# A change to a kernel

A Trainium2 kernel in Tile. Each change is traced through the code before it is run; then its result is given, and at the end why.

## The inputs

From the reference program:

~~~python
D_MODEL = 1024
BATCH = 1
SEQ = 256
DEPTH = 2
GRID_W = 64
CTX_LEN = 256
D_CONV = 512
CONV_K = 31
D_SSD = 512
SSD_HEADDIM = 64
SSD_HEADS = D_SSD // SSD_HEADDIM
SSD_GROUPS = 2
SSD_STATE = 128
SSD_CONV_K = 5
SSD_CHUNK = 128
D_BC = SSD_GROUPS * SSD_STATE
D_XBC = D_SSD + 2 * D_BC
D_MIX = D_CONV + D_SSD
D_IN = 2 * D_CONV + D_SSD + D_XBC + 2 * SSD_HEADS
MOE_GROUPS = 4
MOE_PER_GROUP = 4
N_EXPERTS = MOE_GROUPS * MOE_PER_GROUP
MOE_TOPK = 2
EXPERT_FF = 256
RMS_EPS = 1e-6
LN_EPS = 1e-5
DEPTH_2 = 4
CHUNK = 64
N_MIXERS = 3
EPS = 1e-6
N_FOX = (DEPTH_2 + 2) // 3
N_S5 = (DEPTH_2 + 1) // 3
N_POOL = DEPTH_2 // 3
FOX_HEADS = 16
FOX_HEAD_DIM = D_MODEL // FOX_HEADS
Q_BLOCK = 128
FOX_IN = 3 * D_MODEL + FOX_HEADS
FORGET_BIAS_CENTER = 3.0
S5_GROUP = 16
S5_GROUPS = D_MODEL // S5_GROUP
S5_STATE = 64
S5_DT_MIN = 1e-3
S5_DT_MAX = 1e-1
POOL_WINDOWS = (2, 4, 8, 16)
POOL_GROUPS = len(POOL_WINDOWS)
POOL_WIDTH = D_MODEL // POOL_GROUPS
F32 = jnp.float32
def setup_inputs(seed=0):
    out = dict(first_inputs(seed))
    for name, value in second_inputs(seed + 1).items():
        if name != "x":
            out[name + "_2"] = value
    return out
def setup_inputs(seed=0):
    import zlib
    import numpy as np
    out = dict(_drawn_inputs(seed))
    spreads = {}
    factors = {'g_mix': 3.019,
     'conv_ln_g': 5.606,
     'conv_ln_b': 5.427,
     'ssd_conv_b': 7.797,
     'd_skip': 64.0,
     'ssd_norm_g': 8.363,
     'b_router_group': 39.857,
     'b_router_expert': 27.828,
     's5_a_re_2': 64.0,
     's5_b_re_2': 2.92,
     's5_b_im_2': 2.849,
     's5_c_re_2': 2.9,
     's5_c_im_2': 2.858,
     'pool_b_2': 8.0,
     'g_ffn': 4.906,
     'conv_b': 2.727}
    for name, (base, spread) in spreads.items():
        noise = np.random.default_rng([zlib.crc32(name.encode()), seed]).standard_normal(out[name].shape)
        drawn = base * np.exp(spread * noise) if base else spread * noise
        out[name] = jnp.asarray(drawn.astype(out[name].dtype))
    for name, factor in factors.items():
        out[name] = (out[name] * factor).astype(out[name].dtype)
    return out
~~~

## The kernel

This version passes the check below. Parts that the changes do not touch are left out, as marked.

~~~python
from contextlib import ExitStack
import concourse.bass as bass
import concourse.tile as tile
from concourse import mybir
from concourse._compat import with_exitstack
F32 = mybir.dt.float32
F32R = mybir.dt.float32r
I32 = mybir.dt.int32
BF16 = mybir.dt.bfloat16
AF = mybir.ActivationFunctionType
ALU = mybir.AluOpType
AX = mybir.AxisListType
PSUM = bass.MemoryType.PSUM
P = 128
D = 1024
KC = D // P
T = 256
# ... lines 18 to 22 left out
N_EXP = 16
class Net:
    def __init__(self, ctx, tc, inp, out):
        self.ctx, self.tc, self.nc, self.i, self.out = ctx, tc, tc.nc, inp, out
        self.cp = ctx.enter_context(tc.tile_pool(name="consts", bufs=1))
# ... lines 28 to 30 left out
    def mm(self, out, a, b, start, stop):
        return self.nc.tensor.matmul(out, a, b, start=start, stop=stop, skip_group_check=True)
    def mm3(self, out, wh, wl, xh, xl, start, stop):
        self.mm(out, wh, xh, start, False)
        self.mm(out, wh, xl, False, False)
        self.mm(out, wl, xh, False, stop)
    def split(self, hi, lo, src, lo_eng=None):
        self.nc.scalar.activation(hi, src, AF.Copy)
        (lo_eng or self.nc.vector).tensor_tensor(lo, src, hi.bitcast(F32), op=ALU.subtract)
# ... lines 40 to 46 left out
    def piece(self, src, shape, lo_eng=None, pool=None):
        p, n = pool or (self.wp, self.wbufs[1])
        wh = p.tile([P] + shape, F32R, name="wh", tag="wh", bufs=n)
        wl = p.tile([P] + shape, F32R, name="wl", tag="wl", bufs=n)
        self.split(wh, wl, src, lo_eng)
        return wh, wl
    def consts(self):
# ... lines 54 to 88 left out
        self.pick = self.cp.tile([P, 16], F32R, name="pick")
# ... lines 90 to 93 left out
    def rstd(self, r, ps, n, eps=0):
        self.nc.scalar.activation(r, ps, AF.Sqrt, bias=self.eps[:, eps:eps + 1], scale=1.0 / n)
# ... lines 96 to 99 left out
    def block1(self):
        nc, tc, i = self.nc, self.tc, self.i
        with ExitStack() as c1:
            self.c1p = c1.enter_context(tc.tile_pool(name="consts1", bufs=1))
# ... lines 104 to 108 left out
            self.A = [self.c1p.tile([P, 2, KC, 2], F32, name=f"A{l}") for l in range(2)]
# ... lines 110 to 115 left out
            for l in range(2):
                with ExitStack() as c2:
                    self.tmp = c2.enter_context(tc.tile_pool(name="tmp", bufs=1))
                    self.pm = c2.enter_context(tc.tile_pool(name="pm", bufs=8, space=PSUM))
# ... lines 120 to 150 left out
        with self.tc.high_priority(offset=-60):
# ... lines 152 to 158 left out
        r, at = {}, 0
# ... lines 160 to 166 left out
    def ada(self, l):
        nc, i = self.nc, self.i
        w = i["w_ada"][l].rearrange("(k p) n -> p k n", p=P)
        AD, A, rows = self.AD[l], self.A[l], self.adar
# ... lines 171 to 177 left out
        def turn(b, a0, a1):
            pv = self.PV[l]
            pt = self.pm.tile([P, 4, P], F32, name="adat", tag=self.mmtag)
            for j in range(4):
                nc.tensor.transpose(pt[:, j], rows[:, j], self.ident)
            pt = pt.rearrange("p j (a r) -> p a j r", r=32)
            o = AD[:, 16 * b:16 * b + 16].rearrange("p (a j) s -> p a j s", j=4)
            for a in range(a0, a1):
                nc.vector.tensor_tensor(o[:, a], pt[:, a, :, 0:2], pv["b_ada"][:, 16 * b + 4 * a:16 * b + 4 * a + 4, None].to_broadcast([P, 4, 2]), op=ALU.add)
            if l == 0:
                nc.vector.tensor_tensor(o, o, pt[:, :, :, 2:4], op=ALU.add)
            if b != 1 and a0 == 0:
                n, at, gn = (0, 8, "g_mix") if b == 0 else (1, 32, "g_ffn")
                nc.vector.scalar_tensor_tensor(A[:, n], AD[:, at:at + 8], 1.0, pv[gn][:, :, None].to_broadcast([P, 8, 2]),
                                               op0=ALU.add, op1=ALU.mult)
# ... lines 193 to 261 left out
    def mixer(self, l):
        nc, i = self.nc, self.i
        last = l == 1
        NS = 1 if last else 2
        NX = T * NS
# ... lines 267 to 284 left out
        bc = lambda t: t[:, None, :].to_broadcast([P, 4, 16])
# ... lines 286 to 291 left out
        nc.vector.tensor_tensor(dta, dt, bc(a), op=ALU.mult)
# ... lines 293 to 352 left out
        ws, ps = {}, {}
# ... lines 354 to 388 left out
    def softplus(self, out, x, shape, pool=None):
# ... lines 390 to 463 left out
    def conv_norm(self, l, cz, NX):
        nc, pv = self.nc, self.PV[l]
        t = lambda n: self.tmp.tile([P, NX], F32, name=n, tag="t2", bufs=self.t2b)
        pm = self.pm.tile([P, NX], F32, name="mu", tag="mm")
# ... lines 468 to 470 left out
        nc.scalar.activation(mu, pm, AF.Copy, scale=1.0 / 512)
# ... lines 472 to 474 left out
        ps = self.pm.tile([P, NX], F32, name="ssq", tag="mm")
# ... lines 476 to 483 left out
        self.rstd(r, ps, 512, eps=1)
# ... lines 485 to 490 left out
    def decays(self, dta, NS):
        nc, tmp, pm = self.nc, self.tmp, self.pm
# ... lines 493 to 497 left out
        for s in range(NS):
# ... lines 499 to 501 left out
            rows.append(tmp.tile([P, 2, 2, P], F32R, name="rt", tag="rt", bufs=2))
# ... lines 503 to 528 left out
    def ssd(self, l, xbc, xdt, cz, dt, dta, rows, NS, ssq, conv, cnorm):
        nc, pv, tmp, pm = self.nc, self.PV[l], self.tmp, self.pm
# ... lines 531 to 533 left out
        st = self.b16("st", F32)
# ... lines 535 to 538 left out
        def states():
            pw = pm.tile([P, 2, 16], F32, name="pw", tag="mm")
            self.mm(pw[:, 0, 0:8], self.GT, dta[:, 2, 0:8], True, False)
            self.mm(pw[:, 0, 0:8], self.ones, dta[:, 3, 0:8], False, False)
            self.mm(pw[:, 1, 0:8], self.GT, dta[:, 3, 0:8], False, False)
            self.mm(pw[:, 0, 8:16], self.LT, dta[:, 2, 8:16], False, False)
            self.mm(pw[:, 1, 8:16], self.LT, dta[:, 3, 8:16], False, False)
            self.mm(pw[:, 1, 8:16], self.ones, dta[:, 2, 8:16], False, True)
            wst = tmp.tile([P, 2, 16], F32, name="wst")
            nc.scalar.activation(wst, pw, AF.Exp)
            nc.vector.tensor_tensor(wst, wst, dt[:, 2:4], op=ALU.mult)
            yield
            for j in (2, 3):
                pt = pm.tile([P, 512], F32, name="ptx", tag="mm")
                js = slice(j * P, j * P + P)
                for c in range(4):
                    nc.tensor.transpose(pt[:, c * P:c * P + P], xbc[:, c, js], self.ident)
                for d in range(2):
                    nc.vector.tensor_tensor(hd(xw[:, j - 2, d]), hd(pt), wst[:, j - 2, 8 * d:8 * d + 8, None].to_broadcast([P, 8, 64]), op=ALU.mult)
                pb = pm.tile([P, 2, P], F32, name="ptb", tag="mm")
                for g in range(2):
                    nc.tensor.transpose(pb[:, g], xbc[:, 4 + g, js], self.ident)
                nc.scalar.activation(bt[:, j - 2], pb, AF.Copy)
                yield
            for d in range(2):
                ph = pm.tile([P, 512], F32, name="ph", tag="mm")
                for g in range(2):
                    gs = slice(g * T, g * T + T)
                    for j in range(2):
                        self.mm(ph[:, gs], bt[:, j, g], xw[:, j, d, gs], j == 0 and g == 0, j == 1)
                nc.scalar.activation(h0[:, d], ph, AF.Copy)
                yield
# ... lines 571 to 619 left out
                pys[s, c] = pm.tile([P, T], F32, name="py", tag="mm")
# ... lines 621 to 631 left out
        live, n, before = [], 0, states()
        todo = [(s, c, e) for s in reversed(range(NS)) for c in range(4) for e in range(2)]
        half = len(todo) // 2
        sums = []
        while todo or live or later:
            if todo:
                live.insert(0, head(n, *todo.pop(0)))
            live = [g for g in live if next(g, self) is not self]
# ... lines 640 to 659 left out
        for _ in cnorm:
# ... lines 661 to 676 left out
    def moe0(self, cap):
        nc, tc = self.nc, self.tc
        NS, NT, TC = 2, 2 * T, 4
        with ExitStack() as c2:
# ... lines 681 to 742 left out
            for e in range(N_EXP + 1):
                if e < N_EXP:
# ... lines 745 to 760 left out
                    gh, gl = self.gathered(xy[:, e % 2], gt[:, e % 2], cap, pe)
                    _, sidx, wcol, _, _ = self.slot[e // 4]
# ... lines 763 to 821 left out
    def moe1(self, cap):
        nc, tc = self.nc, self.tc
        NT, TC, G = T, 2, 4
        with ExitStack() as c2, ExitStack() as c3:
# ... lines 826 to 832 left out
                def tile(shape, dt, name, tag=None, bufs=1):
                    tag = tag or name
                    if tag == "ph":
                        tag, bufs = "gu", 2
                    return (pa if tag in ("gu", "py") else pb).tile(shape, dt, name=name, tag=tag, bufs=bufs)
# ... lines 838 to 901 left out
            for e in range(N_EXP + 1):
                if e < N_EXP:
                    g, n = divmod(e, G)
                    if n == 0 and g < 3:
                        onehot()
                        gts.append(tmp.tile([P, 2, KC, G * cap], F32R, name="gt", tag="gt", bufs=2))
                    if e < 12:
                        _, sidx, wcol, _, _ = self.slot[g]
# ... lines 910 to 920 left out
                if e == 13:
                    c3.close()
                    pc = c2.enter_context(tc.tile_pool(name="pacc", bufs=1, space=PSUM))
                    banks = [pc.tile([P, 2, T], F32, name=f"acc{m}") for m in range(KC // 2)]
# ... lines 925 to 945 left out
    def tail(self, acc, part, tmp, pe):
        nc, V = self.nc, self.V
# ... lines 948 to 965 left out
        nc.scalar.activation(r, self.rs1, AF.Copy, scale=EPS)
# ... lines 967 to 974 left out
        self.nc.scalar.activation(h, src, AF.Copy, scale=wcol)
# ... lines 976 to 985 left out
    def gathered(self, t, o, cap, pe):
        nc = self.nc
        gh, gl = o[:, 0], o[:, 1]
# ... lines 989 to 996 left out
    def expert(self, xh, xl, n, ws, tmp, pe, put, rare=None, early=None, ahead=False):
# ... lines 998 to 1005 left out
        bank = dict(tag="px", bufs=self.pxb) if rare else {}
        gu = pe.tile([P, 2, 256], F32, name="gu", **(bank or dict(tag="gu", bufs=2)))
        rs, ready = early or [None, None], {}
        half = lambda q, b: part(ws[q][:, 4 * b:4 * b + 4], [4, 256], None if rare else rs[q][:, 4 * b:4 * b + 4])
        for q in range(2):
            if rare is None and rs[q] is None:
                rs[q] = self.raw(ws[q], KC, 256)
            for b in range(2):
                wh, wl = ready.pop((q, b), None) or half(q, b)
                for kk in range(4):
# ... lines 1016 to 1018 left out
                    self.mm(gu[:n, q], xl[:, k], wh[:, kk], False, k == KC - 1)
# ... lines 1020 to 1023 left out
        hid = tmp.tile([P, 256], F32, name="hid", tag="hid" if rare is None else "t2", bufs=2 if rare is None else self.t2b)
# ... lines 1025 to 1027 left out
        ph = pe.tile([P, 2, P], F32, name="ph", **(bank or dict(tag="ph", bufs=1)))
# ... lines 1029 to 1032 left out
        self.split(hh[:, :, :n], hl[:, :, :n], ph[:, :, :n])
        yield
        rd = None if rare else self.raw(ws[2], 2, D)
        py = pe.tile([P, 2, 512], F32, name="py", bufs=1)
        for q in range(2):
            qs = slice(512 * q, 512 * q + 512)
            wh, wl = part(ws[2][:, :, qs], [2, 512], None if rare else rd[:, :, qs])
            for f in range(2):
                self.mm(py[:n, q], hh[:, f, :n], wh[:, f], f == 0, False)
                self.mm(py[:n, q], hh[:, f, :n], wl[:, f], False, False)
                self.mm(py[:n, q], hl[:, f, :n], wh[:, f], False, f == 1)
            put(py, q)
    def spare(self, t, ws):
        rs = [t[:, q] for q in range(2)]
        for r, w in zip(rs, ws):
            self.nc.sync.dma_start(r, w)
        return rs
    def first_max(self, v, n, tmp, shape):
        nc = self.nc
        m = tmp.tile([P] + shape[:-1], F32, name=n + "m")
        o = tmp.tile([P] + shape, F32, name=n + "o")
        o1 = tmp.tile([P] + shape[:-1], F32, name=n + "1")
        wide = (slice(None),) * len(shape) + (None,)
        b = lambda t: t[wide].to_broadcast([P] + shape)
        desc = self.desc[(slice(None),) + (None,) * (len(shape) - 1)]
        nc.vector.tensor_reduce(m, v, axis=AX.X, op=ALU.max)
        nc.vector.tensor_tensor(o, v, b(m), op=ALU.is_equal)
        nc.vector.tensor_tensor(o, o, desc.to_broadcast([P] + shape), op=ALU.mult)
# ... lines 1061 to 1063 left out
    def router_weights(self, l):
# ... lines 1065 to 1067 left out
        self.split(wrs[:, :, 0:20], wrs[:, :, 20:40], wr)
        self.router = wrs, self.PV[l]["br"]
    def routed(self, l, NS, f, rows, tmp, pr, nf, xs):
# ... lines 1071 to 1078 left out
        def each(k, xh, xl):
# ... lines 1080 to 1086 left out
        self.mod = self.modulated(l, 1, NS, f, each, xs)
        pl = self.turned(pl, 20, TC, pr, tmp, "ph")
        lg = tmp.tile([P, TC, 20], F32, name="lg")
        nc.vector.tensor_tensor(lg, pl[:, :, 0:20], br[:, None, :].to_broadcast([P, TC, 20]), op=ALU.add)
        nc.vector.tensor_tensor(lg, lg, pl[:, :, 20:40], op=ALU.add)
        return lg
    def route(self, TC, lg, tmp, pr):
# ... lines 1094 to 1097 left out
        b16 = lambda t: t[:, :, :, None].to_broadcast([P, TC, 4, 4])
# ... lines 1099 to 1102 left out
        rest = t16("p2")
        nc.vector.scalar_tensor_tensor(rest, o1, -1e30, e, op0=ALU.mult, op1=ALU.add)
        _, o2 = self.first_max(rest, "u", tmp, [TC, 4, 4])
# ... lines 1106 to 1118 left out
        def weights():
            ge, gs = t4("ge"), tmp.tile([P, TC], F32, name="gs")
            tt(ge, g, gm[:, :, None].to_broadcast([P, TC, 4]), ALU.subtract)
# ... lines 1122 to 1125 left out
            tt(ee, e, b16(m1), ALU.subtract)
# ... lines 1127 to 1134 left out
            tt(es, es, gs[:, :, None].to_broadcast([P, TC, 4]), ALU.mult)
            tt(comb, ee, b16(es), ALU.mult)
        return place, f16(comb), f16(kk), weights
    def slots(self, cap, TC, r, tmp, pr):
# ... lines 1139 to 1141 left out
        G = N_EXP // 4
# ... lines 1143 to 1146 left out
        nc.gpsimd.tensor_copy(c[:, :, :, 1], ip[:, :, None].to_broadcast([P, TC, N_EXP]))
# ... lines 1148 to 1155 left out
        for g in range(4):
            gs = slice(G * g, G * g + G)
            oh = tmp.tile([P, TC, G, cap], BF16, name="oh")
            ohr = oh if TC > 2 else tmp.tile([P, TC, G, cap], F32R, name="ohr", bufs=2)
            for j in range(TC):
                nc.vector.tensor_tensor(ohr[:, j], place[:, j, gs, None].to_broadcast([P, G, cap]),
                                        slf[:, None, :cap].to_broadcast([P, G, cap]), op=ALU.is_equal)
            if TC == 2:
                nc.scalar.activation(oh, ohr, AF.Copy)
# ... lines 1165 to 1174 left out
            picked(slice(0, 4))
# ... lines 1176 to 1184 left out
            self.slot.append((gidx, sidx, wcol, ohr, at))
            if g == 0:
                yield
                weights()
                rest = tmp.tile([P, TC, N_EXP], F32, name="rest", tag="t2", bufs=self.t2b)
                nc.vector.tensor_copy(c[:, :, :, 4], comb)
                nc.vector.tensor_tensor(rest, comb, c[:, :, :, 4], op=ALU.subtract)
                nc.vector.tensor_copy(c[:, :, :, 5], rest)
                nc.vector.tensor_tensor(rest, rest, c[:, :, :, 5], op=ALU.subtract)
                nc.vector.tensor_copy(c[:, :, :, 6], rest)
            picked(slice(4, 7))
# ... lines 1196 to 1198 left out
    def overflow(self, cap, TC, r, tmp, pr):
        nc = self.nc
        place, comb, kk, _ = r
# ... lines 1202 to 1210 left out
        cnt = tmp.tile([P, 1], I32, name="cnt")
        nc.vector.tensor_copy(cnt, pn)
        row = tmp.tile([P, TC], I32, name="ovi")
        nc.gpsimd.iota(row, pattern=[[2 * P, TC]], base=0, channel_multiplier=2)
        nc.vector.tensor_tensor(r, kk, row[:, :, None].to_broadcast([P, TC, N_EXP]), op=ALU.add)
        nc.vector.scalar_tensor_tensor(r, r, float(-FAR), o, op0=ALU.add, op1=ALU.mult)
        nc.vector.tensor_scalar(r, r, float(FAR), None, op0=ALU.add)
        ri = tmp.tile([P, TC, N_EXP], I32, name="ovri")
        nc.vector.tensor_copy(ri, r)
        nc.sync.dma_start(od.rearrange("(j p) e -> p j e", p=P), ri)
        nc.sync.dma_start(wd.rearrange("(j p) e -> p j e", p=P), comb)
        return nc.values_load(cnt[0:1, 0:1], min_val=0, max_val=2 * TC * P)
    def block2(self):
        nc, tc, i = self.nc, self.tc, self.i
        with ExitStack() as c1:
            self.tmp = c1.enter_context(tc.tile_pool(name="tmp2", bufs=1))
            self.pm = c1.enter_context(tc.tile_pool(name="pm2", bufs=1, space=PSUM, reuse_waits="tile"))
            with tc.high_priority(offset=-400):
                self.enter2()
            with tc.tile_pool(name="s5p", bufs=1) as self.sp:
                steps = self.s5_setup()
                def aside(n=3):
                    with tc.high_priority(offset=-100):
                        for _ in range(n):
                            next(steps, None)
                self.fox(0, self.V["ffn"][0], aside)
                aside(1000)
            with tc.tile_pool(name="s5c", bufs=1) as sp:
                with tc.tile_pool(name="s5u", bufs=1) as su:
                    self.s5_table(sp, su)
                    self.ffn(0, self.V["mix"][1])
                with tc.tile_pool(name="s5t", bufs=1) as st:
                    self.s5(st, self.V["ffn"][1])
            self.pool_layer(lambda each, aside: self.ffn(1, None, each=each, aside=aside), self.V["mix"][2], self.V["ffn"][2])
            self.ffn(2, self.V["mix"][3])
            self.fox(1, self.V["ffn"][3])
            self.last()
    def bank(self, shape, dt=F32):
        return self.pm.tile(shape, dt, name="mm", tag="mm", bufs=8)
    def acc(self):
        b = [self.bank([P, 2, T]) for _ in range(KC // 2)]
        return [b[m // 2][:, m % 2] for m in range(KC)]
    def b8(self, name, dt=F32R):
        return self.b8p.tile([P, KC, T], dt, name=name, tag="b8", bufs=4)
    def setup2(self):
        nc, i = self.nc, self.i
        o = self.cp.tile([P, 106], F32, name="cols")
        nc.sync.dma_start(o, i["vec2"])
        self.V = dict(mix=[o[:, 8 * q:8 * q + 8] for q in range(4)], ffn=[o[:, 32 + 8 * q:40 + 8 * q] for q in range(4)],
                      final=o[:, 64:72], g1=o[:, 72:80], d=o[:, 80:88], pb=o[:, 88:96], ps=o[:, 96:104])
        self.V["gg"] = self.cp.tile([P, KC], F32, name="gg")
        nc.vector.tensor_tensor(self.V["gg"], self.V["g1"], self.V["mix"][0], op=ALU.mult)
        self.bf = o[0:16, 104:106]
    def enter2(self):
        nc = self.nc
        for k in range(KC):
            x = self.x[:, k]
            nc.scalar.activation(x, x, AF.Copy, scale=self.V["g1"][:, k:k + 1])
            nc.gpsimd.tensor_tensor(x, x, self.rs1, op=ALU.mult)
    def rstd2(self, ps):
        r = self.tmp.tile([P, T], F32, name="rstd", tag="rstd", bufs=2)
        self.nc.scalar.activation(r, ps, AF.Sqrt, bias=self.eps[:, 0:1], scale=1.0 / D)
        self.nc.vector.reciprocal(r, r)
        return r
    def prep_begin(self, g):
        self.g = g
        if g is not None:
            self.gh, self.gl = self.b8("gh"), self.b8("gl")
    def prep(self, k):
        nc = self.nc
        x = self.x[:, k]
        if self.g is not None:
            s = self.g[:, k:k + 1]
            nc.scalar.activation(self.gh[:, k], x, AF.Copy, scale=s)
            nc.vector.scalar_tensor_tensor(self.gl[:, k], x, s, self.gh[:, k].bitcast(F32), op0=ALU.mult, op1=ALU.subtract)
# ... lines 1286 to 1293 left out
    def prep_end(self):
        self.rs = None
    def norm(self):
        if self.rs is None:
            ps = self.bank([P, T])
            for q in range(2):
                self.mm(ps, self.ones, self.sq[q], q == 0, q == 1)
            self.rs = self.rstd2(ps)
        return self.rs
    def ffn(self, l, gnext, lag=3, each=None, aside=None):
        nc, i = self.nc, self.i
        w = i["ffn_w_gate_up_2"][l].rearrange("(k p) n -> p k n", p=P)
        wd = i["ffn_w_down_2"][l].rearrange("(f p) n -> p f n", p=P)
        n = wd.shape[1]
        gh, gl = self.gh, self.gl
        acc, self.layer = self.acc(), l
        with self.tc.tile_pool(name="ffn", bufs=1) as fp:
            left = self.ffn_body(fp, w, wd, n, acc, gh, gl, lag, aside)
            self.prep_begin(gnext)
            first = 2 if lag > 2 else 5
            for m in range(first):
                for q in left[:-1]:
                    self.ffn_down(acc, m, *q)
            for m in range(KC):
                for q in left[-1:] if m < first else left:
                    self.ffn_down(acc, m, *q)
                nc.vector.tensor_tensor(self.x[:, m], self.x[:, m], acc[m], op=ALU.add)
                self.prep(m)
                if each:
                    each(m)
            if not each:
                self.prep_end()
    def ffn_body(self, fp, w, wd, n, acc, gh, gl, lag, aside):
        nc = self.nc
        downs = []
        for c in range(n // 2):
            r = [self.raw(w[:, :, q * n * P + 256 * c:q * n * P + 256 * c + 256], KC, 256) for q in range(2)]
            rd = self.raw(wd[:, 2 * c:2 * c + 2], 2, D)
            for s in range(2):
                f = 2 * c + s
                gu = self.bank([P, 2, T])
                for q in range(2):
                    with self.tc.high_priority(offset=60 if f == 0 and q == 0 else 0):
                        wh, wl = self.piece(r[q][:, :, s * P:s * P + P], [KC, P])
                    for k in range(KC):
                        self.mm3(gu[:, q], wh[:, k], wl[:, k], gh[:, k], gl[:, k], k == 0 and q == 0, k == KC - 1)
                        if k == 3:
                            rs = self.norm()
                t = fp.tile([P, 2, T], F32, name="ft", tag="ft", bufs=2)
                nc.vector.tensor_tensor(t, gu, rs[:, None, :].to_broadcast([P, 2, T]), op=ALU.mult)
# ... lines 1344 to 1348 left out
                self.split(ah, al, a)
# ... lines 1350 to 1353 left out
                downs.append((f, n - 1, *self.piece(rd[:, s], [D], pool=(fp, lag)), ah, al))
                if aside:
                    aside()
# ... lines 1357 to 1359 left out
    def ffn_down(self, acc, m, f, last, dh, dl, ah, al):
        ms = slice(m * P, m * P + P)
        self.mm3(acc[m], dh[:, ms], dl[:, ms], ah, al, f == 0 and m % 2 == 0, f == last)
    def linear(self, ws, src_h, src_l, emit, rest, plan=((0, 0, 7), (1, 0, 7), None, (2, 0, 3), None, (2, 3, 7)), pool=None):
        nw = len(ws)
        raws, open_ = [None] * nw, {}
        def part(c, k0, k1):
            m, q = divmod(c, nw)
            if c not in open_:
                if m % 2 == 0:
                    raws[q] = self.raw(ws[q][:, :, m * P:m * P + 256], KC, 256)
                open_[c] = [*self.piece(raws[q][:, :, m % 2 * P:m % 2 * P + P], [KC, P], pool=pool and c == 3 and (pool, 1)), self.bank([P, T])]
            wh, wl, ps = open_[c]
            for k in range(k0, k1):
                self.mm3(ps, wh[:, k], wl[:, k], src_h[:, k], src_l[:, k], k == 0, k == KC - 1)
        rest = iter(rest)
        for p in plan:
            if p is None:
                next(rest, None)
            else:
                part(*p)
        for _ in rest:
            pass
        for m in range(ws[0].shape[2] // P):
            for c in range(nw * m, nw * m + nw):
                part(c, 7 if c < (4 if pool else 3) else 0, KC)
            emit(m, [open_.pop(nw * m + q)[2] for q in range(nw)])
    def fox(self, j, gnext, aside=None):
        with self.tc.tile_pool(name="fox", bufs=1) as fp:
            oh, ol, rest = self.fox_body(j, fp, aside or (lambda: None))
            self.prep_begin(gnext)
            def emit(m, ps):
                self.nc.vector.tensor_tensor(self.x[:, m], self.x[:, m], ps[0], op=ALU.add)
                self.prep(m)
            self.linear([self.i["fox_w_out_2"][j].rearrange("(k p) n -> p k n", p=P)], oh, ol, emit, rest)
            self.prep_end()
    def fox_body(self, j, fp, aside):
        nc, i = self.nc, self.i
        w = i["fox_w_in_2"][j].rearrange("(k p) n -> p k n", p=P)
        gh, gl = self.gh, self.gl
        t = lambda n, shape, bufs=2, dt=F32: fp.tile(shape, dt, name=n, tag="fox_" + n, bufs=bufs)
        wfh, wfl = self.piece(self.raw(i["fox_f"][:, j].rearrange("p (k n) -> p k n", k=KC), KC, 16), [KC, 16])
        pf = self.bank([16, T])
        for k in range(KC):
            self.mm3(pf, wfh[:, k], wfl[:, k], gh[:, k], gl[:, k], k == 0, k == KC - 1)
        rs = self.norm()
        f = t("f", [16, T], 1)
        nc.vector.tensor_tensor(f, pf, rs[0:16], op=ALU.mult)
# ... lines 1408 to 1410 left out
        nc.vector.tensor_tensor_scan(negc, self.ones[0:16, 0:1].to_broadcast([16, T]), f, 0.0, ALU.mult, ALU.add)
        c48 = t("c48", [P, 3, P], 1, F32R)
        nc.vector.memset(c48.bitcast(F32), 0.0)
        for q, at in ((0, 0), (1, 0), (2, P)):
            nc.vector.tensor_copy(c48[0:16, q], negc[:, at:at + P])
            nc.vector.tensor_tensor(c48[32:48, q], negc[:, at:at + P], c48[0:16, q].bitcast(F32), op=ALU.subtract)
        v = t("v", [P, 2, D], 1)
        for b in range(4):
            r = self.raw(w[:, :, 2 * D + 256 * b:2 * D + 256 * b + 256], KC, 256)
            pv = self.bank([P, 2, 256])
            for h in range(2):
                wh, wl = self.piece(r[:, 4 * h:4 * h + 4], [4, 256])
                aside()
                for kk in range(4):
                    k = 4 * h + kk
                    for q in range(2):
                        qs = slice(q * P, q * P + P)
                        self.mm(pv[:, q], gh[:, k, qs], wh[:, kk], k == 0 and q == 0, False)
                        self.mm(pv[:, q], gh[:, k, qs], wl[:, kk], False, False)
                        self.mm(pv[:, q], gl[:, k, qs], wh[:, kk], False, k == KC - 1)
            if b == 0:
                rcol = t("rcol", [P, 2], 1)
                pr = self.bank([P, 2, P])
                for q in range(2):
                    nc.tensor.transpose(pr[:, q], rs[:, q * P:q * P + P], self.ident)
                nc.vector.tensor_copy(rcol, pr[:, :, 0])
            for q in range(2):
                nc.scalar.activation(v[:, q, 256 * b:256 * b + 256], pv[:, q], AF.Copy, scale=rcol[:, q:q + 1])
        oh, ol = self.b8("oh"), self.b8("ol")
        pend = iter(())
        for a in range(4):
            rq = self.raw(w[:, :, 256 * a:256 * a + 256], KC, 256)
            rk = self.raw(w[:, :, D + 256 * a:D + 256 * a + 256], KC, 256)
            for b in range(2):
                qk = t("qk", [P, 2, T])
                for q, (raw, sc) in enumerate(((rq, 0.125), (rk, 1.0))):
                    wh, wl = self.piece(raw[:, :, b * P:b * P + P], [KC, P])
                    aside()
                    ps = self.bank([P, T])
                    for k in range(KC):
                        self.mm3(ps, wh[:, k], wl[:, k], gh[:, k], gl[:, k], k == 0, k == KC - 1)
                    nc.vector.scalar_tensor_tensor(qk[:, q], ps, sc, rs, op0=ALU.mult, op1=ALU.mult)
                new = self.heads(2 * a + b, qk, v, c48, oh, ol, t)
                next(pend, None)
                next(new)
                next(pend, None)
# ... lines 1457 to 1460 left out
        ps = []
# ... lines 1462 to 1526 left out
    def pool_layer(self, ffn, g, gnext):
        with self.tc.tile_pool(name="cnt", bufs=1) as ct:
            steps = self.bands(ct)
            xh, xl = (ct.tile([P, 2, D], F32R, name=n) for n in ("pxh", "pxl"))
            def each(m):
                px = self.bank([P, 2, P])
                for j in range(2):
                    self.nc.tensor.transpose(px[:, j], self.x[:, m, j * P:j * P + P], self.ident)
                ms = slice(m * P, m * P + P)
                self.split(xh[:, :, ms], xl[:, :, ms], px)
                self.nc.scalar.activation(self.x[:, m], self.x[:, m], AF.Identity, bias=self.pbs[:, m:m + 1])
            ffn(each, lambda: next(steps, None))
            with self.tc.tile_pool(name="pool", bufs=1) as fp:
                self.pool_body(g, gnext, fp, xh, xl)
    def pool_body(self, g, gnext, fp, xh, xl):
        nc, i, x = self.nc, self.i, self.x
        t = lambda n, shape, bufs=2, dt=F32: fp.tile(shape, dt, name=n, tag="pl_" + n, bufs=bufs)
        wp = i["pool_w_2"][0]
        ps = self.bank([P, 2])
# ... lines 1546 to 1549 left out
        self.rstd(r, ps, D)
        bh, bl = (t(n, [P, 2, 4, T], 1, F32R) for n in ("bh", "bl"))
        for j in range(2):
            ts = slice(0, P + 16) if j == 0 else slice(P, T)
            rest = slice(P + 16, T) if j == 0 else slice(0, P)
            for b in (bh, bl):
                nc.gpsimd.memset(b[:, j, :, rest].bitcast(F32), 0.0)
            o = self.band[:, j, :, ts]
            nc.scalar.activation(bh[:, j, :, ts], o, AF.Copy, scale=r[:, j:j + 1])
            nc.vector.scalar_tensor_tensor(bl[:, j, :, ts], o, r[:, j:j + 1], bh[:, j, :, ts].bitcast(F32), op0=ALU.mult, op1=ALU.subtract)
        self.prep_begin(gnext)
        def window(gi):
            dm = t("dm", [P, 2, T], 3)
            dh, dl = t("dh", [P, 2, T], 3, F32R), t("dl", [P, 2, T], 3, F32R)
            for q in range(2):
                k = 2 * gi + q
                ks = slice(k * P, k * P + P)
                ps = self.bank([P, T])
                for j in range(2):
                    self.mm3(ps, xh[:, j, ks], xl[:, j, ks], bh[:, j, gi], bl[:, j, gi], j == 0, j == 1)
                nc.vector.scalar_tensor_tensor(dm[:, q], ps, g[:, k:k + 1], self.ic[:, gi], op0=ALU.mult, op1=ALU.mult)
                self.split(dh[:, q], dl[:, q], dm[:, q])
# ... lines 1572 to 1574 left out
        for gi in range(4):
            if gi + 1 < 4:
                ahead.append(window(gi + 1))
            dh, dl, wh, wl = ahead.pop(0)
            for q in range(2):
                m = 2 * gi + q
                ps = self.bank([P, T])
                for k in range(2):
                    ms = slice(q * P, q * P + P)
                    self.mm3(ps, wh[:, k, ms], wl[:, k, ms], dh[:, k], dl[:, k], k == 0, k == 1)
                nc.vector.scalar_tensor_tensor(x[:, m], ps, self.V["ps"][:, m:m + 1], x[:, m], op0=ALU.mult, op1=ALU.add)
                self.prep(m)
        self.prep_end()
    def s5_setup(self):
        nc, i = self.nc, self.i
        v = nc.vector
        NS = 32
        sp = self.sp
        arena, at = sp.tile([P, 4096], F32, name="s5a"), [0]
        def take(*shape):
            n = 1
            for q in shape:
# ... lines 1597 to 1599 left out
            return o if len(shape) == 1 else o.rearrange("p (s c) -> p s c", c=shape[-1])
# ... lines 1601 to 1607 left out
        self.s5r = self.cp.tile([P, NS], F32, name="s5r")
# ... lines 1609 to 1612 left out
        v.tensor_tensor(self.s5r, r, r, op=ALU.mult)
# ... lines 1614 to 1618 left out
        v.tensor_tensor(thl, th, thh, op=ALU.subtract)
        it = sp.tile([P, 16], I32, name="it16")
        nc.gpsimd.iota(it, pattern=[[1, 16]], base=0, channel_multiplier=0)
        n16 = sp.tile([P, 16], F32, name="n16")
        v.tensor_copy(n16, it)
        cs = sp.tile([P, 2, 2, NS, 16], F32, name="s5cs")
        ang, lo, kk = big(), big(), big()
        yield
        for q in range(2):
            if q:
                v.tensor_scalar(n16, n16, 16.0, None, op0=ALU.mult)
            nb = n16[:, None, :].to_broadcast([P, NS, 16])
            bc = lambda t: t[:, :, None].to_broadcast([P, NS, 16])
            v.tensor_tensor(ang, bc(thh), nb, op=ALU.mult)
            yield
            yield from self.reduce(ang, kk)
            v.tensor_tensor(lo, bc(thl), nb, op=ALU.mult)
# ... lines 1636 to 1640 left out
        lr, li, den, t1, fr, fi, gr, gi = (tt() for _ in range(8))
# ... lines 1642 to 1653 left out
        v.tensor_tensor(fi, fi, t1, op=ALU.subtract)
        v.tensor_tensor(fi, fi, den, op=ALU.mult)
        yield
        for o, a, b, op in ((gr, fr, fi, ALU.subtract), (gi, fi, fr, ALU.add)):
# ... lines 1658 to 1662 left out
        for q in range(2):
            b = big()
            nc.sync.dma_start(b, i["s5_v"][:, 96 + 512 * q:608 + 512 * q].rearrange("p (s c) -> p s c", c=16))
            bm.append(b)
# ... lines 1667 to 1669 left out
        fb = lambda t: t[:, :, None].to_broadcast([P, NS, 16])
        pads = [take(KC, P), sp.tile([P, KC, P], F32, name="pad2")]
        ct = sp.tile([P, 2, KC, P], F32, name="s5ct")
        mat = lambda: sp.tile([P, KC, P], F32, name="s5m", tag="s5m", bufs=2)
        def store(t, q):
            self.tc.keep_in_program_order(nc.gpsimd.dma_start(self.bcd.rearrange("m p q n -> q p m n")[q], t))
        def turned(dst, pad, scale):
            for m in range(0, KC, 4):
                ps = self.bank([P, 4, P])
                for b in range(4):
                    nc.tensor.transpose(ps[:, b], pad[:, m + b], self.ident)
                nc.scalar.activation(dst[:, m:m + 4], ps, AF.Copy, scale=scale)
# ... lines 1682 to 1690 left out
        def placed(q):
            p4 = pads[q].rearrange("p m (s e c) -> p (m s) e c", s=4, e=2)
            for e in range(2):
                es = slice(64 * e, 64 * e + 64)
                v.tensor_tensor(p4[es, :, e], ang[es], lo[es], op=ALU.add if q else ALU.subtract)
# ... lines 1696 to 1704 left out
        ps = self.bank([P, KC, 32])
        for m in range(KC):
            for a in range(4):
                r = slice(32 * a, 32 * a + 32)
# ... lines 1709 to 1712 left out
        for a in range(4):
            r = slice(32 * a, 32 * a + 32)
            nc.scalar.activation(cb[r, :, r], ps[r], AF.Copy)
        store(cb, 8)
        yield
        for n, (f, g) in enumerate(((fr, fi), (gr, gi))):
# ... lines 1719 to 1727 left out
        lam = lambda t: t[:, :, None].to_broadcast([P, NS, 32])
        for q, op in enumerate((ALU.add, ALU.subtract)):
            b = mat()
            v.tensor_tensor(c4(b), c4(ct[:, q]), lam(lr), op=ALU.mult)
            yield
            u = pads[q]
            v.tensor_tensor(c4(u), c4(ct[:, 1 - q]), lam(li), op=ALU.mult)
            yield
            v.tensor_tensor(b, b, u, op=op)
            store(b, 6 + q)
            yield
    def s5_table(self, sp, su):
        nc = self.nc
# ... lines 1741 to 1746 stand in the diff
        for s in range(NS):
            if s % 8 == 0:
                cs = su.tile([P, 4, 8, 16], F32, name="cs8", tag="cs8", bufs=2)
                for q in range(4):
                    keep(g.dma_start(cs[:, q], csd[:, q, s:s + 8]))
            a = lambda q: cs[:, 2 + q, s % 8, :, None].to_broadcast([P, 16, 8])
            b = lambda q: cs[:, q, s % 8, None, 0:16:2].to_broadcast([P, 16, 8])
            o = lambda q: self.tab[:, s, q].rearrange("p (a b) -> p a b", a=16)
            u = su.tile([P, 16, 8], F32, name="tabu", tag="tabu", bufs=1)
            tt(u, a(1), b(1), op=ALU.mult)
            tt(o(0), a(0), b(0), op=ALU.mult)
            tt(o(0), o(0), u, op=ALU.subtract)
            u = su.tile([P, 16, 8], F32, name="tabu", tag="tabu", bufs=1)
# ... lines 1760 to 1762 left out
    def reduce(self, x, k):
# ... lines 1764 to 1766 left out
        v.tensor_scalar(k, k, magic, None, op0=ALU.subtract)
# ... lines 1768 to 1771 left out
    def cos_sin(self, c, s, x, a):
        nc, v = self.nc, self.nc.vector
        pi = 3.141592653589793
        yield from self.reduce(x, a)
        v.tensor_scalar(x, x, 3.1415925, -3.1415925, op0=ALU.min, op1=ALU.max)
        nc.scalar.activation(a, x, AF.Abs)
        yield
        v.tensor_scalar(a, a, -1.0, pi / 2, op0=ALU.mult, op1=ALU.add)
        yield
        nc.scalar.activation(s, x, AF.Sin)
        nc.scalar.activation(c, a, AF.Sin)
    def s5(self, st, gnext):
        nc, i = self.nc, self.i
# ... lines 1785 to 1831 stand in the diff
                raw = self.raw(w[:, :, P * m:P * m + 256], KC, 256)
            wh, wl = self.piece(raw[:, :, m % 2 * P:m % 2 * P + P], [KC, P])
            us[m] = t("u", [P, 2, P], 4)
            bcs[m] = t("bc", [P, 11, P], 3)
            nc.sync.dma_start(bcs[m][:, 0:9], self.bcd[m])
# ... lines 1837 to 1853 stand in the diff
            g = t("g", [P, T])
            done = nc.scalar.activation(g, ps[1], AF.Sigmoid)
            if m == KC - 1:
                self.roots(done)
            nc.vector.tensor_tensor(g, ps[0], g, op=ALU.mult)
# ... lines 1859 to 1865 stand in the diff
        out = []
        def each(m):
            y = self.tmp.tile([P, T], F32, name="finy", tag="rstd", bufs=2)
            nc.scalar.activation(y, self.x[:, m], AF.Copy, scale=self.V["final"][:, m:m + 1])
            if m % 4 == 0:
                out.append([self.bank([P, 4, P]) for _ in range(2)])
            for j in range(2):
                nc.tensor.transpose(out[m // 4][j][:, m % 4], y[:, j * P:j * P + P], self.ident)
        self.ffn(3, None, each=each)
        ps = self.bank([P, 2])
        for j in range(2):
            for q in range(2):
                self.mm(ps[:, j:j + 1], self.sq[q][:, j * P:j * P + P], self.ones[:, 0:1], j == 0 and q == 0, j == 1 and q == 1)
        r = self.tmp.tile([P, 2], F32, name="rcol")
        self.rstd(r, ps, D)
        o = self.b8("fin", F32).rearrange("p k t -> p (k t)").rearrange("p (j h n) -> p j h n", j=2, h=2)
        dst = self.out.rearrange("a (j p) (h n) -> j p (a h) n", p=P, h=2)
        for j in range(2):
            for h in range(2):
                ps = out[h][j].rearrange("p a b -> p (a b)")
                if h:
                    nc.scalar.activation(o[:, j, h], ps, AF.Copy, scale=r[:, j:j + 1])
                else:
                    nc.vector.tensor_scalar(o[:, j, h], ps, r[:, j:j + 1], None, op0=ALU.mult)
            nc.sync.dma_start(dst[j], o[:, j])
# ... lines 1891 to 1895 left out
def layout(inputs):
# ... lines 1897 to 1901 left out
    new = {}
    for n in ("x", "ctx"):
        new[n] = a.pop(n)[0].reshape(T, KC, P).transpose(2, 1, 0)
# ... lines 1905 to 1908 left out
    for l in range(2):
        v = [col(c)] + [col(w[n][l]) for n in ("b_ada", "g_mix", "g_ffn", "conv_b", "conv_ln_g", "conv_ln_b", "ssd_conv_b",
                                               "ssd_norm_g", "conv_w", "ssd_conv_w")]
        v.append(col(np.repeat(w["d_skip"][l], 64)))
        v += [wide(w[n][l]) for n in ("dt_bias", "a_log", "b_router_group", "b_router_expert")]
        v.append(chunks(a["w_in"][l, :, 2560:2576]))
        v.append(chunks(np.concatenate([w["w_router_group"][l], w["w_router_expert"][l]], axis=1)))
        new[f"vec{l}"] = np.concatenate(v, axis=1)
    new["vec2"] = np.concatenate([col(a.pop(n)) for n in ("mix_norm_g_2", "ffn_norm_g_2", "final_norm_g_2", "g_final", "s5_d_2",
                                                          "pool_b_2", "pool_scale_2")]
                                 + [np.pad(a.pop("fox_b_f_2").T, ((0, P - 16), (0, 0)))], axis=1)
    new["fox_f"] = np.stack([chunks(m[:, 3 * D:]) for m in a["fox_w_in_2"]], axis=1)
    two = lambda v: v.reshape(32, 2, 64, -1).transpose(1, 2, 0, 3).reshape(P, -1)
    new["s5_v"] = np.concatenate([two(a.pop(n)) for n in ("s5_a_re_2", "s5_a_im_2")]
# ... lines 1923 to 1925 left out
    for q, n in enumerate(("s5_c_re_2", "s5_c_im_2")):
# ... lines 1927 to 1929 left out
    new["s5_c"] = cm.reshape(P, 2, KC, P)
    a.update(new)
    return {n: np.ascontiguousarray(v) for n, v in a.items()}
def kernel(**inputs):
# ... lines 1934 to 1937 left out
    for name, a in layout(inputs).items():
        arrays["in_" + name] = a
        aps[name] = nc.dram_tensor("in_" + name, a.shape, mybir.dt.from_np(a.dtype), kind="ExternalInput").ap()
    out = nc.dram_tensor("out", (1, T, D), F32, kind="ExternalOutput").ap()
# ... lines 1942 to 1945 left out
~~~

## The check

Each version is built for the chip and then run in the instruction-level simulator with its race detector on. The run must end, and the outputs must be finite and agree with the reference within bounds. A version can fail by a data race, a semaphore race, a deadlock, NaN or inf, wrong values, a read of memory that it has not written, or a refusal by the build. The simulator fills memory that was never written with NaN and refuses most reads of bytes that still belong to an earlier tile. Tile gives a tile its slot at its first write; tiles of one tag take their slots in the order in which the code first writes them, while other ready work may be reordered; a deadlock over slots is found when the kernel is built. The race detector takes semaphore waits and drains, with what follows from them, as order. Queue order serves between TensorE's matmuls and transposes, except in the row-tile case below; on another engine it does not order a compute instruction's write after an earlier compute instruction's read, whatever the distance. It also counts as data races, when nothing orders them, two engines on one PSUM bank and 32-partition quadrant, reads included; two matmuls from different row tiles of one tiling mode into one bank and quadrant; and two Pool instructions in which different Q7 cores both read or both write the same 16 partitions, the cores being counted from each operand's start partition. A wait on an engine's compute instruction covers its earlier compute instructions. Most reads of SBUF or PSUM bytes last written under another tensor's name are refused, padding included.

## Change 1, to the kernel above

~~~diff
--- before.py
+++ after.py
@@ -1741,6 +1741,13 @@
         NS = 32
         csd = self.csd.rearrange("p (a s c) -> p a s c", a=4, s=NS)
         self.tab = sp.tile([P, NS, 2, P], F32, name="s5tab")
+        self.rtab = sp.tile([P, KC, 2, T], F32, name="s5rt")
+        rt = self.rtab.rearrange("p m e (h t) -> p m e h t", h=2)
+        rr = self.s5r.rearrange("p (m h e) -> p m e h", m=KC, h=2)
+        for e in range(2):
+            for h in range(2):
+                nc.scalar.activation(rt[:, :, e, h], rr[:, :, e, h, None].to_broadcast([P, KC, P]), AF.Copy)
+        nc.gpsimd.memset(rt[:, :, :, :, 0:1], 0.0)
         keep = self.tc.keep_in_program_order
         g = nc.gpsimd
         tt = lambda *a, **k: keep(g.tensor_tensor(*a, **k))
@@ -1785,47 +1792,57 @@
         w = i["s5_w_in_2"][0].rearrange("(k p) n -> p k n", p=P)
         t = lambda n, shape, bufs=2, dt=F32: st.tile(shape, dt, name=n, tag="s5_" + n, bufs=bufs)
         yh, yl = self.b8("yh"), self.b8("yl")
-        ys, us, bcs = {}, {}, {}
-        live = []
+        us, bcs, live = {}, {}, []
         halves = lambda a: a.rearrange("p (k j) -> p j k", j=2)
-        def state(m, a):
-            s = 4 * m + a
-            r = slice(32 * a, 32 * a + 32)
-            tab, bc, u = self.tab[:, s], bcs[m], us[m]
-            bu = self.bank([P, 2, P])
-            for q in range(2):
-                for j in range(2):
-                    self.mm(bu[:, q], bc[r, 2 * j + q], u[r, j], q == 0 and j == 0, q == 1 and j == 1)
-            A, B, Z = t("A", [P, 2, P], 3), t("B", [P, 2, P], 3), t("Z", [P, 2, P], 2)
-            nc.vector.tensor_tensor(A, bu, tab, op=ALU.mult)
-            nc.vector.tensor_tensor(B[:, 0], bu[:, 0], tab[:, 1], op=ALU.mult)
-            nc.vector.tensor_tensor(B[:, 1], bu[:, 1], tab[:, 0], op=ALU.mult)
-            nc.gpsimd.tensor_tensor(Z[:, 0], A[:, 0], A[:, 1], op=ALU.add)
-            nc.gpsimd.tensor_tensor(Z[:, 1], B[:, 1], B[:, 0], op=ALU.subtract)
+        strip = lambda a: slice(32 * a, 32 * a + 32)
+        four = [P, 2, 2, P]
+        def states(m):
+            bc, u = bcs[m], us[m]
+            bu = [self.bank([P, 2, 2, P]) for _ in range(2)]
+            for j in range(2):
+                for q in range(2):
+                    for a in range(4):
+                        self.mm(bu[a % 2][:, q, a // 2], bc[strip(a), 2 * j + q], u[strip(a), j], j == 0 and q == 0 and a < 2, j == 1)
+            tabs = [self.tab[:, 4 * m + e:4 * m + 4:2].rearrange("p h q t -> p q h t") for e in range(2)]
+            Z = []
+            for e in range(2):
+                A, B = t("A", four, 4), t("B", four, 4)
+                Z.append(t("Z", four, 3))
+                nc.vector.tensor_tensor(A, bu[e], tabs[e], op=ALU.mult)
+                nc.vector.tensor_tensor(B, bu[e], tabs[e][:, ::-1], op=ALU.mult)
+                nc.gpsimd.tensor_tensor(Z[e][:, 0], A[:, 0], A[:, 1], op=ALU.add)
+                nc.gpsimd.tensor_tensor(Z[e][:, 1], B[:, 1], B[:, 0], op=ALU.subtract)
             yield
-            rr = self.s5r[:, s:s + 1].to_broadcast([P, P])
-            for q in range(2):
-                nc.vector.tensor_tensor_scan(Z[:, q], rr, Z[:, q], 0.0, ALU.mult, ALU.add)
-            A, B = t("A", [P, 2, P], 3), t("B", [P, 2, P], 3)
-            nc.vector.tensor_tensor(A, Z, tab, op=ALU.mult)
-            nc.gpsimd.tensor_tensor(B[:, 0], Z[:, 0], tab[:, 1], op=ALU.mult)
-            nc.gpsimd.tensor_tensor(B[:, 1], Z[:, 1], tab[:, 0], op=ALU.mult)
+            AB = []
+            for e in range(2):
+                for q in range(2):
+                    z = Z[e][:, q].rearrange("p h t -> p (h t)")
+                    nc.vector.tensor_tensor_scan(z, self.rtab[:, m, e], z, 0.0, ALU.mult, ALU.add)
+                A, B = t("A", four, 4), t("B", four, 4)
+                nc.vector.tensor_tensor(A, Z[e], tabs[e], op=ALU.mult)
+                nc.vector.tensor_tensor(B, Z[e], tabs[e][:, ::-1], op=ALU.mult)
+                AB.append((A, B))
             yield
-            if a == 0:
-                ys[m] = self.bank([P, 2, P])
-            y = ys[m]
-            self.mm(y[r, 0], bc[:, 8, r], u[:, 0], True, False)
-            for n, (q, v) in enumerate(((0, A[:, 0]), (2, A[:, 1]), (1, B[:, 0]), (1, B[:, 1]))):
-                odd, even = ((4, 6), (5, 7), (9, 10))[q]
-                self.mm(y[r, 1], bc[:, odd, r], v, False, n == 3)
-                self.mm(y[r, 0, 1:], bc[:, even, r], v[:, 0:P - 1], False, n == 3)
-            if a == 3:
-                yy = t("yy", [P, T])
-                nc.vector.scalar_tensor_tensor(halves(yy), u, self.V["d"][:, m:m + 1], y, op0=ALU.mult, op1=ALU.add)
-                nc.scalar.activation(yy, yy, AF.Gelu_apprx_tanh)
-                self.split(yh[:, m], yl[:, m], yy)
+            y = self.bank([P, 2, P])
+            for a in range(4):
+                self.mm(y[strip(a), 0], bc[:, 8, strip(a)], u[:, 0], True, False)
+            for n in range(4):
+                odd, even = ((4, 6), (5, 7), (9, 10), (9, 10))[(0, 2, 1, 1)[n]]
+                q, pick = ((0, 0), (1, 0), (0, 1), (1, 1))[n]
+                for o in range(2):
+                    for a in range(4):
+                        v = AB[a % 2][pick][:, q, a // 2]
+                        r = strip(a)
+                        if o == 0:
+                            self.mm(y[r, 1], bc[:, odd, r], v, False, n == 3)
+                        else:
+                            self.mm(y[r, 0, 1:], bc[:, even, r], v[:, 0:P - 1], False, n == 3)
+            yy = t("yy", [P, T], 1)
+            nc.vector.scalar_tensor_tensor(halves(yy), u, self.V["d"][:, m:m + 1], y, op0=ALU.mult, op1=ALU.add)
+            nc.scalar.activation(yy, yy, AF.Gelu_apprx_tanh)
+            self.split(yh[:, m], yl[:, m], yy)
         def turn(*new):
-            live[:] = [g for g in [*new, *live] if next(g, self) is not self]
+            live[:] = [g for g in [*live, *new] if next(g, self) is not self]
         raw = None
         for m in range(KC):
             if m % 2 == 0:
@@ -1837,17 +1854,16 @@
             for q in range(2):
                 nc.scalar.activation(bcs[m][:, 9 + q], bcs[m][:, 4 + 2 * q], AF.Copy, scale=-1.0)
             ps = self.bank([P, T])
-            for a in range(4):
-                for k in (2 * a, 2 * a + 1):
-                    self.mm3(ps, wh[:, k], wl[:, k], self.gh[:, k], self.gl[:, k], k == 0, k == KC - 1)
-                rs = self.norm()
-                if 4 * m + a >= 8:
-                    turn(state(*divmod(4 * m + a - 8, 4)))
+            for k in range(KC):
+                self.mm3(ps, wh[:, k], wl[:, k], self.gh[:, k], self.gl[:, k], k == 0, k == KC - 1)
+                if k == 3:
+                    rs = self.norm()
             nc.vector.tensor_tensor(us[m], halves(ps), halves(rs), op=ALU.mult)
+            if m:
+                turn(states(m - 1))
         wg = i["s5_w_glu_2"][0].rearrange("(k p) n -> p k n", p=P)
-        def states():
-            for s in range(4 * KC - 8, 4 * KC):
-                yield turn(state(*divmod(s, 4)))
+        def rest():
+            yield turn(states(KC - 1))
             while live:
                 yield turn()
         def emit(m, ps):
@@ -1859,7 +1875,7 @@
             nc.vector.tensor_tensor(self.x[:, m], self.x[:, m], g, op=ALU.add)
             self.prep(m)
         self.prep_begin(gnext)
-        self.linear([wg[:, :, q * D:q * D + D] for q in range(2)], yh, yl, emit, states(), ((0, 0, 2), None, (0, 2, 4), None, (0, 4, 6), None, (1, 0, 2), None, (1, 2, 4), None, (1, 4, 6), None, (2, 0, 2), None, (2, 2, 4), None, (2, 4, 6), None, (0, 6, 7), (1, 6, 7), (2, 6, 7), (3, 0, 7)), st)
+        self.linear([wg[:, :, q * D:q * D + D] for q in range(2)], yh, yl, emit, rest(), (None, (0, 0, 5), None, (1, 0, 5), (2, 0, 5), (0, 5, 6), (1, 5, 6), None, (2, 5, 6), (0, 6, 7), (1, 6, 7), (2, 6, 7)))
         self.prep_end()
     def last(self):
         nc = self.nc
~~~

### Trace

1. The diff by hunks.
- Hunk 1 (`s5_table`): adds `self.rtab`, shape [P, 8, 2, 256] fp32, in pool `s5c`. Four ScalarE copies from `self.s5r` fill it, and a GpSimd memset then clears column 0 of each half.
- Hunk 2 (`s5`): `state(m, a)` becomes `states(m)`, which handles four strips at once. It uses two PSUM tiles `bu[0]`, `bu[1]` of [P, 2, 2, P]. Tags `s5_A`, `s5_B` (bufs 4) and `s5_Z` (bufs 3) grow to [P, 2, 2, P], and `yy` drops to bufs 1. The scan runs over 256 columns with `rtab`. The `y` matmuls are reordered, and `turn` now advances old generators first.
- Hunk 3: the `u` projection runs all eight k, and `turn(states(m - 1))` follows the write of `us[m]`.
- Hunk 4: `rest()` replaces the old generator. `linear` gets a new plan and no `pool`.

2. The table `rtab`. Is each entry the decay of the right state?
- `rr` reads `s5r` as `(m h e)`, so s = 4m + 2h + e.
- In `states`, strip a goes to `bu[a % 2][:, q, a // 2]`, so e = a % 2, h = a // 2 and a = 2h + e. The two indexings agree.
- `tabs[e]` takes `4*m+e : 4*m+4 : 2`, which is again s = 4m + e + 2h.
- The four copies cover all (e, h), so every byte is written under the name `s5rt` before `s5` reads it.
- `memset(rt[:, :, :, :, 0:1], 0.0)` zeroes the multiplier at columns 0 and 128. At column 128 the scan gives 0·state + z, a clean restart for h = 1. At column 0 the initial value is already 0.0. The merged scan equals two separate scans.
- The memset overlaps the ScalarE writes on the same tile, a write-after-write that Tile's access history orders. It is the only Pool instruction that touches `rtab`.

3. The `bu` matmuls: tile sizes. Each `bu[e]` holds 2·2·128 = 512 fp32 per partition, which is 2 KiB, exactly one bank. The operands are `bc[strip(a), 2*j+q]` and `u[strip(a), j]`, 32 partitions starting at 32a. The Trainium skill page "TensorE: Matmul & The Clock Gate" states that the operands' start partition fixes the row tile. Strip a is therefore row tile a. The output `bu[..][:, q, a // 2]` spans all 128 partitions, so all four quadrants.

4. The `bu` matmuls: running the loop, with a innermost.
- j=0, q=0: a=0 writes bank X (`bu[0]`) columns 0–127 from row tile 0, with start. a=1 writes bank Y columns 0–127 from row tile 32, with start. a=2 writes bank X columns 128–255 from row tile 64. a=3 writes bank Y columns 128–255 from row tile 96.
- j=0, q=1: a=0 returns to bank X, columns 256–383, from row tile 0, directly behind the row tile 64 write of that bank.
- j=1, q=1 (last trip): the same alternation, with X from tiles 0 and 64 and Y from tiles 32 and 96.
- Accumulation flags: `j == 0 and q == 0 and a < 2` gives one start per bank. The other groups use disjoint columns, find their bits clear at j=0 and add at j=1. The arithmetic is right.

5. Is anything ordering a=0 against a=2 in bank X?
- Both are TensorE instructions with the same 32-row shape, so one tiling mode, different row tiles, the same bank and the same four quadrants.
- The Trainium skill page "PSUM — Partial Sum Buffer" states that different row tiles cannot access one bank at the same time, that software must synchronise them, and that such writes were measured to raise the collision error.
- Under Tile, two TensorE instructions get queue order only, and the check excludes queue order across row tiles.
- Could a wait fall between them? All sixteen matmuls read `bcs[m]` and `us[m]`. Both are produced before `turn(states(m - 1))` and are already waited on at a=0. A wait for the slot of `bu[1]` at a=1 would be on an earlier reader of that bank, which cannot depend on the a=0 matmul.
- No line reads `bu[0]` until `nc.vector.tensor_tensor(A, bu[e], ...)`, after all sixteen.
- The removed code allocated `bu = self.bank([P, 2, P])` per strip, one row tile per live tile and so per bank. That separation is gone. The pair is unordered on every schedule, first in `states(0)` at m = 1.

6. Slots for A and B (bufs 4), with old generators first.
- m=1: S0 phase 1 takes A#0, A#1.
- m=2: S0 phase 2 takes #2, #3 (held in `AB`). S1 phase 1 takes #4, #5, needing #0 and #1, whose GpSimd readers were traced at m=1.
- m=3: S0 phase 3 reads #2, #3. S1 phase 2 takes #6, #7, and S2 phase 1 takes #8, #9, on the slots that #2 to #5 give back.
- Every release depends on instructions traced earlier, so no cycle forms.
- Z (bufs 3): S1's second Z, #3, needs #0, last read in S0 phase 2, traced just before.
- `bcs` (bufs 3): `bcs[3]` needs `bcs[0]`, last read in S0 phase 3, traced later in the same trip m=3. Those matmuls need only `AB`, `us[0]` and a bank, none of which depends on `bcs[3]`, and the scheduler may run ready work ahead. `us` with bufs 4 has one trip more of room.

7. The `y` bank. `y[strip(a), 0]` with start clears quadrant a only, since each output covers 32 partitions. The operands `bc[:, .., r]`, `u` and `v` span 128 partitions, so these are column tiles of a single row tile, held by queue order. Mapping: n=0 gives A[:,0] with (4,6). n=1 gives A[:,1] with (9,10). n=2 and n=3 give B[:,0] and B[:,1] with (5,7). `tabs[e][:, ::-1]` yields B0 = Z0·tab1 and B1 = Z1·tab0. The terms match the old ones.

8. The `linear` plan.
- Before `linear`, the turn at m=7 finishes S4, so `yh[:, 0..4]` are traced.
- The first None finishes S5 and the second finishes S6. The third finishes S7.
- `(0, 5, 6)` follows S5, and `(0, 6, 7)` follows S6. k=7 is issued in the main loop with `c < 3`.
- Each of c = 0, 1, 2 covers k = 0..6 exactly once. Whether tags `wh`/`wl` have three slots rests on `self.wbufs`, which is left out. The default plan also keeps three pieces open.

9. Space. `rtab` adds 16384 B per partition. A and B grow from 3072 B to 8192 B each, and Z from 2048 B to 6144 B. `yy` saves 1024 B, and the dropped pool pieces save 8192 B. That is about +5 KiB in `s5t`, and +16 KiB through `ffn(0)` and `s5`. The pools that set the total are left out, so the sum cannot be formed.

10. Weighing. Values, slots and the plan close on printed lines. A refusal for space is possible but not shown, and it would come earlier if it came. The fault shown by the code is in step 5: `self.mm(bu[a % 2][:, q, a // 2], ...)` sends row tiles 0 and 64, and likewise 32 and 96, into one bank and quadrant with only queue order. The forecast is a PSUM data race at the first `states(0)`.

Verdict before the run: it fails with a data race (chance of passing: 12 in 100).

### Result

The version failed with a data race.

~~~text
PsumBankConflict: PSUM bank conflict (core 0): PE WRITE(mm_14536) and the earlier PE WRITE(mm_14536) both use PSUM bank 5, partitions 0-31, and nothing orders them: the earlier instruction is PE instruction #7751 and engine PE is only synchronized with PE instructions through #7726. PSUM collision: two Tensor Engine matmuls from different row tiles (stationary operands at SBUF partitions 0 and 64, tiling mode 32x128) write the same PSUM bank quadrant (partitions 0-127 and 0-127) without ordering. The PE array runs different row tiles of one tiling mode concurrently; on trn2 this is NRT error 1004 (PSUM_COLLISION) at 4 or more fp32 columns per matmul and silently wrong sums at 1-2 columns.
Prior Instruction I-14538 :  PE Matmult wait:S[DVE_49]>=1818 out=[dt.float32@mm_14536_set:[[512, 128], [1, 128]]] in=[dt.float32@u_14464_set:[[256, 32], [1, 128]], dt.float32@bc_14465_set:[[1408, 32], [1, 128]]] start_tensor_calc=True stop_tensor_calc=False tile_size=(32, 128) tile_position=(0, 0) 
Current Instruction I-14540 :  PE Matmult out=[dt.float32@mm_14536_set+128:[[512, 128], [1, 128]]] in=[dt.float32@u_14464_set+16384:[[256, 32], [1, 128]], dt.float32@bc_14465_set+90112:[[1408, 32], [1, 128]]] start_tensor_calc=False stop_tensor_calc=False tile_size=(32, 128) tile_position=(64, 0) 
~~~

## Trying a fix

Step 5 of the trace found this fault: `mm_14536` is `bu[0]`, #7751 (I-14538) its a=0 write, and I-14540 its a=2 write at +128 from row tile 64. Each strip needs its own bank through both `j` trips.

~~~diff
--- before.py
+++ after.py
@@ -1799,9 +1799,9 @@
         def states(m):
             bc, u = bcs[m], us[m]
-            bu = [self.bank([P, 2, 2, P]) for _ in range(2)]
+            bu = [self.bank([P, 2, P]) for _ in range(4)]
             for j in range(2):
                 for q in range(2):
                     for a in range(4):
-                        self.mm(bu[a % 2][:, q, a // 2], bc[strip(a), 2 * j + q], u[strip(a), j], j == 0 and q == 0 and a < 2, j == 1)
+                        self.mm(bu[a][:, q], bc[strip(a), 2 * j + q], u[strip(a), j], j == 0 and q == 0, j == 1)
             tabs = [self.tab[:, 4 * m + e:4 * m + 4:2].rearrange("p h q t -> p q h t") for e in range(2)]
             Z = []
@@ -1809,6 +1809,8 @@
                 A, B = t("A", four, 4), t("B", four, 4)
                 Z.append(t("Z", four, 3))
-                nc.vector.tensor_tensor(A, bu[e], tabs[e], op=ALU.mult)
-                nc.vector.tensor_tensor(B, bu[e], tabs[e][:, ::-1], op=ALU.mult)
+                for h in range(2):
+                    tab = tabs[e][:, :, h]
+                    nc.vector.tensor_tensor(A[:, :, h], bu[2 * h + e], tab, op=ALU.mult)
+                    nc.vector.tensor_tensor(B[:, :, h], bu[2 * h + e], tab[:, ::-1], op=ALU.mult)
                 nc.gpsimd.tensor_tensor(Z[e][:, 0], A[:, 0], A[:, 1], op=ALU.add)
                 nc.gpsimd.tensor_tensor(Z[e][:, 1], B[:, 1], B[:, 0], op=ALU.subtract)
~~~

Four live tiles occupy four banks, so only one row tile writes each bank; q=0 alone starts it, and q=1 finds clear bits. Strip 2h+e matches the table and output. A trip now takes six banks of eight, and three open `linear` banks coexist with four `bu` tiles or one `y`. Release of each `bu` needs only earlier-traced work, so a slot deadlock looks unlikely. A second fault hidden behind this early stop remains the main risk. Chance of passing: 84 in 100.

The patched version passed the check.

The run confirms the repair: four `[P, 2, P]` tiles keep each row tile in its own bank, so it cures the fault (not run on a chip). The batched scan and `y` order stay. Given up: the two-strip multiplies out of PSUM become one per strip, eight instead of four in each `states`, and four banks serve instead of two.

## Why change 1 failed

The rule stands in the message and in the Trainium skill page "PSUM — Partial Sum Buffer": different row tiles of one tiling mode must not write one bank quadrant unsynchronised. The kernel before the change took `bu = self.bank([P, 2, P])` per strip, so each bank saw one row tile at a time. A chip would be harmed: message and page agree on the collision error from 4 fp32 columns per matmul, and these write 128 (not run on a chip).

The trace in hindsight. Step 5 decided it, on the loop run in step 4, and both hold. The doubts of step 8 (`self.wbufs`) and step 9 (pool totals) rested on left-out lines; the build settles both for this version: no refusal for space, no slot deadlock, which also bears out step 6. This version stopped at the conflict, before its values could be compared. The patched version keeps the table, the scan, the `y` matmuls and the plan of steps 2, 7 and 8, and it agreed with the reference, so no second fault was hidden there.

To carry over. When matmuls on operand strips of fewer than 128 partitions are merged into shared PSUM tiles, list for each bank and quadrant the start partitions of the operands that write it. Two row tiles of one tiling mode that write one bank and quadrant need a wait or an explicit drain between them, or separate banks or quadrants; disjoint columns and TensorE queue order do not serve.
